# A change to a kernel

A Trainium2 kernel in Tile. Each change is traced through the code before it is run; then its result is given, and at the end why.

## The inputs

From the reference program:

~~~python
D_MODEL = 1024
BATCH = 1
SEQ = 1024
DEPTH = 1
GRID_W = 64
CTX_LEN = 256
D_MIX = D_MODEL
D_SSM = D_MIX // 2
SSM_HEADDIM = 64
SSM_HEADS = D_SSM // SSM_HEADDIM
SSM_STATE = 128
SSM_GROUPS = 2
SSM_CONV = 5
SSD_CHUNK = 128
XBC_DIM = D_SSM + 2 * SSM_GROUPS * SSM_STATE
D_CONV = D_MIX - D_SSM
CONV_WIDTH = 31
IN_COLS = D_SSM + XBC_DIM + 2 * SSM_HEADS + 2 * D_CONV
PEER_HEADS = 8
PEER_KEY_DIM = 256
N_KEYS = 128
N_EXPERTS = N_KEYS * N_KEYS
PEER_TOPK = 16
PEER_BLOCK = 128
EPS = 1e-6
kernel_name = "hymba_ssd_conformer_peer_dit_layer"
_first_inputs = setup_inputs
~~~

The reference program's inputs, by name, type and shape:

~~~text
x: float32 [1, 1024, 1024]
c: float32 [1, 1024]
ctx: float32 [1, 256, 1024]
c_ctx: float32 [1024]
ada_w: float32 [1, 1024, 6144]
ada_b: float32 [1, 6144]
norm1_w: float32 [1, 1024]
norm2_w: float32 [1, 1024]
w_in: float32 [1, 1024, 2576]
ssm_conv_w: float32 [1, 5, 1024]
ssm_conv_b: float32 [1, 1024]
ssm_dt_bias: float32 [1, 2, 8]
ssm_a_log: float32 [1, 2, 8]
ssm_d: float32 [1, 8]
ssm_norm_w: float32 [1, 512]
cfm_conv_w: float32 [1, 31, 512]
cfm_conv_b: float32 [1, 512]
cfm_ln_w: float32 [1, 512]
cfm_ln_b: float32 [1, 512]
w_out: float32 [1, 1024, 1024]
peer_wq: float32 [1, 1024, 2048]
peer_subkeys: float32 [1, 8, 2, 128, 128]
peer_u: float32 [1, 16384, 1024]
peer_v: float32 [1, 16384, 1024]
final_norm_w: float32 [1024]
~~~

## The kernel

This version passes the check below. Parts that the changes do not touch are left out, as marked.

~~~python
import math
from contextlib import ExitStack
import concourse.bass as bass
import concourse.tile as tile
from concourse import mybir
from concourse._compat import with_exitstack
F32 = mybir.dt.float32
F32R = mybir.dt.float32r
BF16 = mybir.dt.bfloat16
I32 = mybir.dt.int32
U32 = mybir.dt.uint32
AF = mybir.ActivationFunctionType
OP = mybir.AluOpType
PSUM = bass.MemoryType.PSUM
DRAM = bass.MemoryType.DRAM
P = 128
D = 1024
KD = D // P
T = 1024
NT = T // P
TC = 256
NTC = TC // P
TA = T + TC
NZ = NT + NTC
GW = 64
ROWS = T // GW
NH = 8
# ... lines 28 to 30 left out
NEXP = 16384
TOPK = 16
EPS = 1e-6
NEG = -3.0e38
# ... lines 35 to 44 stand in the diff
def mm3(nc, out, a, b, n, start=True, stop=True):
    for t, (i, j) in enumerate(((1, 0), (0, 1), (0, 0))):
        for k in range(n):
            nc.tensor.matmul(out, a(k)[i], b(k)[j], start=start and t == 0 and k == 0,
                             stop=stop and t == 2 and k == n - 1)
@with_exitstack
def layer_kernel(ctx, tc, A, dbg=None):
# ... lines 52 to 54 left out
    glob = ctx.enter_context(tc.tile_pool(name="glob", bufs=1))
    small = ctx.enter_context(tc.tile_pool(name="small", bufs=2))
    dram = ctx.enter_context(tc.tile_pool(name="dram", bufs=1, space=DRAM))
    cst = glob.tile([P, 5, P], F32, name="cst")
    nc.sync.dma_start(cst, A["consts"])
# ... lines 60 to 65 stand in the diff
        v = small.tile(shape, F32, name=name + "v")
        s = small.tile(shape, F32, name=name + "s")
        nc.vector.tensor_scalar(v, src, scale, EPS, op0=OP.mult, op1=OP.add)
        nc.scalar.activation(s, v, AF.Sqrt)
        nc.vector.reciprocal(s, s)
        q = small.tile(shape, F32, name=name + "q")
        nc.vector.tensor_tensor(q, s, s, op=OP.mult)
        nc.vector.tensor_tensor(q, q, v, op=OP.mult)
        nc.vector.tensor_scalar(q, q, -0.5, 1.5, op0=OP.mult, op1=OP.add)
        nc.vector.tensor_tensor(dst, q, s, op=OP.mult)
    s2c = glob.tile([P, KD], F32, name="s2c")
    b2c = glob.tile([P, KD], F32, name="b2c")
    n2c = glob.tile([P, KD], F32, name="n2c")
    adab = glob.tile([P, 48], F32, name="adab")
    sc = glob.tile([P, KD, 2], F32, name="sc")
# ... lines 81 to 88 stand in the diff
    cfm = mixp.tile([P, 4, T], F32, name="cfm")
    zs = mixp.tile([P, 4, T], F32, name="zs")
    xsT = mixp.tile([P, 4, TA + 4], F32, name="xsT")
    bc_st = ExitStack()
# ... lines 93 to 96 left out
    gater = mixp.tile([P, D], F32, name="gater")
# ... lines 98 to 102 left out
    lpr = bc_st.enter_context(tc.tile_pool(name="lpr", bufs=2))
    psL = bc_st.enter_context(tc.tile_pool(name="psL", bufs=1, space=PSUM))
    ada = A["ada_w"].rearrange("(k p) n -> p k n", p=P)
    inp = ExitStack()
    psA = inp.enter_context(tc.tile_pool(name="psA", bufs=3, space=PSUM))
# ... lines 108 to 113 left out
    def load(n):
        if n < len(order):
            WT[n] = wp.tile([P, KD, P], F32, name="w", bufs=1)
            nc.sync.dma_start(WT[n], A["w_in_t"][order[n]])
    def split(n):
        if n < len(order):
            w = WT[n]
            WT[n] = wp.tile([P, KD, P], F32R, name="wh"), wp.tile([P, KD, P], F32R, name="wl")
            hi_lo(nc, *WT[n], w, nc.gpsimd)
    def modulate(j):
        sl = slice(T, TA) if j else slice(0, T)
        for k in range(KD):
            src = xc[:, k] if j else xk[k]
# ... lines 127 to 131 left out
    with ExitStack() as st:
# ... lines 133 to 143 left out
        rawp = st.enter_context(tc.tile_pool(name="rawp", bufs=1, side="right"))
        raw = []
        for j in range(8):
            raw.append(rawp.tile([P, KD, 256], F32, name=f"raw{j}"))
# ... lines 148 to 160 left out
        def rows(pm, js):
# ... lines 162 to 164 left out
        def columns(j2, pm):
            rw = lpr.tile([P, KD, P], F32, name="ld")[:2].rearrange("p k n -> p (k n)")
            pT = psB.tile([P, KD, 2], F32, name="pm")
            for j in range(2):
                sl = slice(j * 512, j * 512 + 512)
# ... lines 170 to 174 left out
        pm = psA.tile([2, D], F32, name="pa")
# ... lines 176 to 187 left out
        pm = psA.tile([2, D], F32, name="pa")
        rows(pm, (4, 5))
        prb = psA.tile([P, T], F32, name="pa")
# ... lines 191 to 225 left out
    def modulation():
        nc.sync.dma_start(gater, A["ada_b"][2048:3072].partition_broadcast(P))
        last = []
        def spread(j, wa):
            row, k = j // KD, j % KD
# ... lines 231 to 235 left out
            else:
                nc.vector.scalar_tensor_tensor(wa, pr, 1.0, ident, op0=OP.mult, op1=OP.mult,
                                               accum_out=(b2c if row == 1 else s2c)[:, k:k + 1])
# ... lines 239 to 284 left out
    with ExitStack() as st:
# ... lines 286 to 301 left out
        def project(n, ctx_too):
            wh, wl = WT.pop(n)
            out = psA.tile([P, T], F32, name="pa")
            for half in range(2):
                sl = slice(half * 512, half * 512 + 512)
# ... lines 307 to 310 left out
            sl = slice(T, TA)
            mm3(nc, out_c, lambda k: (wh[:, k], wl[:, k]), lambda k: (h1h[:, k, sl], h1l[:, k, sl]), KD)
            return out, out_c
        def conv31(i, uf):
            u, acc = uf.rearrange("p (r c) -> p r c", c=GW), cfm[:, i].rearrange("p (r c) -> p r c", c=GW)
            half = K31 // 2
            n = GW if i < 2 else ROWS
            for o in range(-half, half + 1):
                if o == 0 or abs(o) >= n:
                    continue
                dst, src = slice(max(0, -o), n - max(0, o)), slice(max(0, o), n + min(0, o))
# ... lines 322 to 332 left out
        def layer_norm():
            yield -1
            pmn = psA.tile([P, T], F32, name="pa")
            for i in range(4):
                for half in range(2):
                    sl = slice(half * 512, half * 512 + 512)
                    nc.tensor.matmul(pmn[:, sl], ones, cfm[:, i, sl], start=i == 0, stop=i == 3)
            yield -1
            pvr = psA.tile([P, T], F32, name="pa")
            for i in range(4):
# ... lines 343 to 346 left out
                for half in range(2):
                    sl = slice(half * 512, half * 512 + 512)
# ... lines 349 to 402 left out
        for n, c in enumerate(order):
# ... lines 404 to 426 left out
            elif c == 20:
                dtT = cp.tile([P, TA], F32, name="t")[:16]
                nc.scalar.activation(dtT[:, :T], p[:16], AF.Copy)
                nc.scalar.activation(dtT[:, T:], pc[:16], AF.Copy)
# ... lines 431 to 433 left out
                queue.append(time_steps(pdt))
                next(queue[-1])
            else:
# ... lines 437 to 443 left out
                nc.scalar.activation(xp[:, 2:T + 2], p, AF.Copy)
                if i < 6:
                    nc.scalar.activation(xp[:, T + 6:T + 6 + TC], pc, AF.Copy)
                nc.scalar.activation(dst, xp[:, 2:2 + m], AF.Copy, scale=cw5[:, i, 2:3])
                queue.insert(min(1, len(queue)), conv5(i, xp, dst, m))
        for q in queue:
            for _ in q:
                pass
# ... lines 452 to 457 left out
        dbg("xsT", xsT)
        dbg("bcT", BT)
        dbg("cT", CT)
# ... lines 461 to 466 stand in the diff
    h2p = sel.enter_context(tc.tile_pool(name="h2p", bufs=1, side="right"))
    h2T = h2p.tile([P, KD, T], F32, name="h2T")
    y = xsT[:, :, :T]
    keys = key_products()
    def step_keys(n):
        for _ in range(n):
            next(keys, None)
    def cols(z):
        return slice(z * P, z * P + P) if z < NT else slice(T + 4 + (z - NT) * P, T + 4 + (z - NT) * P + P)
    with ExitStack() as st:
        s1p = st.enter_context(tc.tile_pool(name="s1p", bufs=1))
        s2p = st.enter_context(tc.tile_pool(name="s2p", bufs=2))
        psS = st.enter_context(tc.tile_pool(name="psS", bufs=2, space=PSUM))
        psG = st.enter_context(tc.tile_pool(name="psG", bufs=1, space=PSUM))
        xn, bn, C, E = {}, {}, {}, {}
        def natural(z):
            ctxz = z >= NT
            xn[z] = (s2p if ctxz else s1p).tile([P, 512], F32, name="xnc" if ctxz else f"xn{z}")
            bn[z] = (s2p if ctxz else s1p).tile([P, 256], F32, name="bnc" if ctxz else f"bn{z}")
            px = psG.tile([P, 4, P], F32, name="pdg")
            for i in range(4):
                nc.tensor.transpose(px[:, i], xsT[:, i, cols(z)], ident)
            nc.scalar.activation(xn[z], px.rearrange("p a b -> p (a b)"), AF.Copy)
            pb = psG.tile([P, 2, P], F32, name="pcb")
            for g in range(2):
                nc.tensor.transpose(pb[:, g], BT[:, g, cols(z)], ident)
            nc.scalar.activation(bn[z], pb.rearrange("p a b -> p (a b)"), AF.Copy)
            if not ctxz:
                nc.gpsimd.tensor_tensor(y[:, :, cols(z)], y[:, :, cols(z)], dcol[:, :, None].to_broadcast([P, 4, P]), op=OP.mult)
        def weigh(z, d):
            xw = s2p.tile([P, NH, HD], F32, name="xw")
# ... lines 498 to 500 left out
        def state(z, d, h, xw):
# ... lines 502 to 508 left out
            else:
                tmp = s2p.tile([P, 512], F32, name="htmp", bufs=1)
# ... lines 511 to 523 left out
        def carried(z, d, h):
            sl = slice(z * P, z * P + P)
# ... lines 526 to 581 left out
        def mask(z):
            em = C[z]
            sl = slice(z * P, z * P + P)
# ... lines 585 to 589 left out
        def within(z):
            em = C.pop(z)
            sl = slice(z * P, z * P + P)
# ... lines 593 to 627 left out
        for _ in keys:
# ... lines 629 to 631 left out
    with ExitStack() as st:
# ... lines 633 to 666 left out
        def first(z):
# ... lines 668 to 675 left out
            hi_lo(nc, cath[:, :4], catl[:, :4], g)
        def multiply(z, half, x1):
            xr, cath, catl = B[z]
            cs = slice(half * 512, half * 512 + 512)
            p = psO.tile([P, 512], F32, name="po")
            for k0 in (4, 0):
                mm3(nc, p, lambda k: (cath[:, k0 + k], catl[:, k0 + k]), lambda k: (woh[:, k0 + k, cs], wol[:, k0 + k, cs]), 4,
                    start=k0 == 4, stop=k0 == 0)
            return p
        def residual(z, half, x1, p):
            cs = slice(half * 512, half * 512 + 512)
            nc.vector.tensor_tensor(x1[:, cs], p, gater[:, cs], op=OP.mult)
            nc.vector.tensor_tensor(x1[:, cs], x1[:, cs], B[z][0][:, cs], op=OP.add)
        def norm2(z, x1):
            xr = B[z][0]
            nc.sync.dma_start(x1_dram[z * P:(z + 1) * P], x1)
            ss = op2.tile([P, 1], F32, name="ss")
            nc.scalar.activation(xr, x1, AF.Square, accum_out=ss)
            rsqrt(r2[:, z:z + 1], ss, 1.0 / D, [P, 1], "r2")
            nc.scalar.activation(xr, x1, AF.Copy, scale=r2[:, z:z + 1])
        def modulate2(z):
            xr = B.pop(z)[0]
            sl = slice(z * P, z * P + P)
            for k4 in range(2):
# ... lines 700 to 703 left out
                for a in range(4):
                    k = k4 * 4 + a
                    if k4:
# ... lines 707 to 714 stand in the diff
        scale(0)
        gated(1)
        for k in (4, 5, 6, 7, 0, 1, 2, 3):
            hi_lo(nc, woh[:, k], wol[:, k], h2T[:, k], nc.gpsimd if k % 2 else None)
# ... lines 719 to 721 left out
        for z in range(NT):
            x1 = op2.tile([P, D], F32, name="x1")
            if z + 1 < NT:
# ... lines 725 to 727 left out
            if z + 1 < NT:
                second(z + 1)
            if z + 2 < NT:
                gated(z + 2)
            p = multiply(z, 1, x1)
            if z + 2 < NT:
                squares(z + 2)
            if z + 1 < NT:
                first(z + 1)
            if z:
                modulate2(z - 1)
            residual(z, 1, x1, p)
            norm2(z, x1)
# ... lines 741 to 757 stand in the diff
        SC, fill = {}, []
# ... lines 759 to 769 stand in the diff
            ps = psQ.tile([P, 512], F32, name="pq")
            for k in range(KD):
                nc.tensor.matmul(ps, h2T[:, k, z * P:(z + 1) * P], m[:, k, hh * 512:hh * 512 + 512],
                                 start=k == 0, stop=k == KD - 1)
                if k % 2 and k < KD - 1:
                    yield
# ... lines 776 to 857 stand in the diff
            yield
            pt = psT.tile([P, 3, P], F32, name="pt")
# ... lines 860 to 866 stand in the diff
                    nc.tensor.matmul(pg[:, j], o2[:, j], o1[:, j], start=True, stop=True)
                return t4, pg
            def store(t4, pg):
                if t4 % 16 == 0:
                    stg[0] = gst.tile([P, P, P // 2], F32, name="stg")
                o = t4 % 16 * 4
# ... lines 873 to 889 stand in the diff
                    for j in range(4):
                        t = t4 * 4 + j
                        nc.scalar.activation(o1[:, j], iot, AF.Abs, bias=tr[:, 0, t:t + 1], scale=-1.0)
                    nc.scalar.activation(o1, o1, AF.Relu, bias=ones[:, 0:1], scale=-1.0)
                return t4, o1, o2
            stg = [None]
            got = [None] * 3
            for t4 in range(P // 4 + 3):
                if got[2]:
                    store(*got[2])
                got = [second(t4) if t4 < P // 4 else None, got[0] and first(*got[0]), got[1] and outer(*got[1])]
                yield
        def natural():
            for z, k4 in [(z, k4) for z in range(ND, NT) for k4 in range(2)]:
                pt = psT.tile([P, 4, P], F32, name="pt")
                for a in range(4):
                    nc.tensor.transpose(pt[:, a], h2T[:, k4 * 4 + a, z * P:(z + 1) * P], ident)
                hn = tp2.tile([P, 4, P], F32, name="o1")
                nc.scalar.activation(hn, pt, AF.Copy)
                nc.sync.dma_start(h2n_dram[(z - ND) * P:(z - ND + 1) * P, k4 * 512:k4 * 512 + 512],
                                  hn.rearrange("p k t -> p (k t)"))
                yield
# ... lines 912 to 970 stand in the diff
                    g = gp.tile([P, D], F32, name="gr")
# ... lines 972 to 992 stand in the diff
                    if e == 0:
# ... lines 994 to 1007 stand in the diff
        class In:
# ... lines 1009 to 1030 stand in the diff
                    nc.scalar.activation(ga[:, half * TH:half * TH + TH], self.pa[half], AF.Gelu)
                nc.vector.tensor_tensor(ga, ga, self.gm.rearrange("p b t -> p (b t)"), op=OP.mult)
                W[self.e] = wpl.tile([P, TD], F32R, name="wh"), wpl.tile([P, TD], F32R, name="wl")
                hi_lo(nc, *W[self.e], ga)
        class Out:
            def __init__(self, g, half, i):
                self.g, self.half, self.i, self.e = g, half, i, g * GE + i
                self.cs = slice(half * 512, half * 512 + 512)
            def load(self):
# ... lines 1040 to 1047 stand in the diff
                if i == 0:
                    Out.pv = [psV.tile([P, 512], F32, name=f"pv{t}") for t in range(ND)]
                wh, wl = W[self.e]
                for t in range(ND):
                    sl = slice(t * P, t * P + P)
# ... lines 1053 to 1083 stand in the diff
            if n + 1 < len(seq):
                seq[n + 1].split()
            x.mm()
            x.post()
        for _ in steps:
# ... lines 1089 to 1095 stand in the diff
    c = np.ascontiguousarray
    def col(a, n):
        return c(a.reshape(n, P).T)
    w_in = i["w_in"][0]
    order = np.concatenate([np.arange(0, 1536), np.arange(1552, 2576)])
    wt = np.zeros((21, P, KD, P), np.float32)
    wt[:20] = w_in[:, order].reshape(KD, P, 20, P).transpose(2, 1, 0, 3)
    wt[20, :, :, :16] = w_in[:, 1536:1552].reshape(KD, P, 16).transpose(1, 0, 2)
    tri = np.arange(P)
    consts = np.stack([np.eye(P), tri[:, None] <= tri[None], tri[:, None] >= tri[None], tri[:, None] < tri[None],
# ... lines 1106 to 1112 stand in the diff
        "norm1_w_c": col(i["norm1_w"][0], KD), "norm2_w_c": col(i["norm2_w"][0], KD), "norm2_w": i["norm2_w"][0],
        "w_in_t": wt,
        "ssm_conv_w_c": c(i["ssm_conv_w"][0].reshape(K5, 8, P).transpose(2, 1, 0)),
        "ssm_conv_b_c": col(i["ssm_conv_b"][0], 8),
        "dt_bias": c(i["ssm_dt_bias"][0].reshape(16)), "a_log": c(i["ssm_a_log"][0].reshape(16)),
        "ssm_d_c": c(np.repeat(i["ssm_d"][0], HD).reshape(4, P).T),
        "ssm_norm_w_c": col(i["ssm_norm_w"][0], 4),
        "cfm_conv_w_c": c(i["cfm_conv_w"][0].reshape(K31, 4, P).transpose(2, 1, 0)),
        "cfm_vec_c": c(np.stack([i["cfm_conv_b"][0], i["cfm_ln_w"][0], i["cfm_ln_b"][0]]).reshape(3, 4, P).transpose(2, 0, 1)),
# ... lines 1122 to 1124 left out
        "peer_u": i["peer_u"][0], "peer_ut": c(i["peer_u"][0].reshape(P, P, KD, P).transpose(0, 3, 2, 1)),
        "peer_v": i["peer_v"][0],
        "final_norm_w": i["final_norm_w"],
    }
def kernel(**inputs):
    import numpy as _np
    import concourse.bacc as _bacc
    from concourse.bass_utils import run_bass_kernel_spmd as _run
# ... lines 1133 to 1138 left out
    aps["out"] = nc.dram_tensor("out_0_dram", (T, D), F32, kind="ExternalOutput").ap()
# ... lines 1140 to 1142 left out
    return r.results[0]["out_0_dram"].reshape(1, T, D)
~~~

## The check

Each version is built for the chip and then run in the instruction-level simulator with its race detector on. The run must end, and the outputs must be finite and agree with the reference within bounds. A version can fail by a data race, a semaphore race, a deadlock, NaN or inf, wrong values, a read of memory that it has not written, or a refusal by the build. The simulator fills memory that was never written with NaN and refuses most reads of bytes that still belong to an earlier tile. Tile gives a tile its slot at its first write; tiles of one tag take their slots in the order in which the code first writes them, while other ready work may be reordered; a deadlock over slots is found when the kernel is built.

## Change 1, to the kernel above

~~~diff
--- before.py
+++ after.py
@@ -35,10 +35,16 @@
 ND = 5
 TD = ND * P
 TH = TD // 2
+NS = 7
 NGB = 5
+IN_US, OUT_US = 18, 11
 GE = 8
-STAIR = [(i, TOPK // (i + 1)) for i in range(TOPK)]
-NCAND = sum(n for _, n in STAIR)
+SUMS = [(0, 1, 0, 16), (1, 2, 0, 8), (2, 3, 0, 5), (3, 4, 0, 4), (4, 5, 0, 3), (5, 8, 0, 2), (8, 16, 0, 1)]
+UPPER = [(0, 1, 0, 8), (1, 2, 0, 4), (2, 4, 0, 2), (4, 8, 0, 1)]
+LOWER = [(0, 1, 8, 16), (1, 2, 4, 8), (2, 3, 2, 5), (3, 4, 2, 4), (4, 5, 1, 3), (5, 8, 1, 2), (8, 16, 0, 1)]
+NCAND, NUP = 50, 20
+def pairs(pieces):
+    return [(i, j) for i0, i1, j0, j1 in pieces for i in range(i0, i1) for j in range(j0, j1)]
 def hi_lo(nc, hi, lo, src, eng=None):
     nc.scalar.activation(hi, src, AF.Copy)
     (eng or nc.vector).tensor_tensor(lo, src, hi.bitcast(F32), op=OP.subtract)
@@ -60,6 +66,8 @@
     ident, upper, lower, lt_s, gt_s = (cst[:, i] for i in range(5))
     ones = glob.tile([P, P], F32, name="ones")
     nc.vector.memset(ones, 1.0)
+    iot = glob.tile([P, P], F32, name="iot")
+    nc.sync.dma_start(iot, A["iota"][:P].partition_broadcast(P))
     epsc = glob.tile([P, 1], F32, name="epsc")
     nc.vector.memset(epsc, EPS)
     def rsqrt(dst, src, scale, shape, name):
@@ -81,8 +89,8 @@
     m_dram = dram.tile([D, 2048], F32, name="m_dram")
     row_dram = dram.tile([1, D], F32, name="row_dram")
     x1_dram = dram.tile([T, D], F32, name="x1_dram")
-    h2_dram = dram.tile([P, KD, TD], F32, name="h2_dram")
     h2n_dram = dram.tile([T - TD, D], F32, name="h2n_dram")
+    sc_dram = dram.tile([NT - NS, 4, P, 512], F32, name="sc_dram")
     g_dram = dram.tile([ND, P, P, P], F32, name="g_dram")
     mix = ExitStack()
     mixp = mix.enter_context(tc.tile_pool(name="mixp", bufs=1))
@@ -461,6 +469,8 @@
     inp.close()
     tops = ctx.enter_context(tc.tile_pool(name="tops", bufs=1, side="right"))
     r2 = tops.tile([P, NT], F32, name="r2")
+    lex = tops.tile([P, NCAND], F32, name="lex")
+    nc.sync.dma_start(lex, A["iota"][P:].partition_broadcast(P))
     gates = tops.tile([P, NT - ND, P], F32, name="gates")
     idx = tops.tile([P, NT - ND, P], I32, name="idx")
     sel = ExitStack()
@@ -707,8 +717,6 @@
                         nc.vector.tensor_scalar(h2T[:, k, sl], pt[:, a], s2c[:, k:k + 1], b2c[:, k:k + 1], op0=OP.mult, op1=OP.add)
                     else:
                         nc.scalar.activation(h2T[:, k, sl], pt[:, a], AF.Identity, bias=b2c[:, k:k + 1], scale=s2c[:, k:k + 1])
-            if z < ND:
-                nc.sync.dma_start(h2_dram[:, :, sl], h2T[:, :, sl])
         gated(0)
         squares(0)
         second(0)
@@ -741,17 +749,124 @@
         modulate2(NT - 1)
     mix.close()
     dbg("h2T", h2T)
+    late = ExitStack()
+    e1 = e2 = hh2 = hl2 = None
+    U = {}
+    def load_u(e):
+        u = e2.tile([P, KD, P], F32, name="u")
+        nc.sync.dma_start(u, A["peer_ut"][e])
+        return u
+    def split_u(u):
+        uh = e2.tile([P, KD, P], F32R, name="uh")
+        ul = e2.tile([P, KD, P], F32R, name="ul")
+        hi_lo(nc, uh, ul, u, nc.gpsimd)
+        return uh, ul
+    def multiply_u(uh, ul, pa):
+        for t, (x, y) in enumerate(((uh, hl2), (ul, hh2), (uh, hh2))):
+            for half in range(2):
+                for k in range(KD):
+                    nc.tensor.matmul(pa[half], x[:, k], y[:, k, half * TH:half * TH + TH],
+                                     start=t == 0 and k == 0, stop=t == 2 and k == KD - 1)
+        return pa
+    def prepare():
+        U[0], U[1] = load_u(0), load_u(1)
+        for k in range(KD):
+            hi_lo(nc, hh2[:, k], hl2[:, k], h2T[:, k, :TD], nc.gpsimd)
+            if k in (2, 5):
+                U[k // 3] = split_u(U[k // 3])
+                U[2 + k // 3] = load_u(2 + k // 3)
+            yield
+        done[0] = multiply_u(*U.pop(0), [psA.tile([P, TH], F32, name="pa") for _ in range(2)])
+    done = {}
+    def select(z, tp, nh, scores, put):
+        def together(chains):
+            for c in zip(*chains):
+                for f in c:
+                    f()
+                yield len(c)
+        def top16(v8, i8, src, tmp):
+            return [lambda: nc.vector.max(v8[:, 0:8], src),
+                    lambda: nc.vector.max_index(i8[:, 0:8], v8[:, 0:8], src),
+                    lambda: nc.vector.match_replace(tmp, v8[:, 0:8], src, NEG),
+                    lambda: nc.vector.max(v8[:, 8:16], tmp),
+                    lambda: nc.vector.max_index(i8[:, 8:16], v8[:, 8:16], tmp)]
+        def stair(eng, src, c, pieces):
+            o = 0
+            for i0, i1, j0, j1 in pieces:
+                w, n = i1 - i0, j1 - j0
+                eng.tensor_tensor(c[:, :, o:o + w * n].rearrange("p h (a b) -> p h a b", b=n),
+                                  src[:, :, 0, i0:i1, None].to_broadcast([P, nh, w, n]),
+                                  src[:, :, 1, None, j0:j1].to_broadcast([P, nh, w, n]), op=OP.add)
+                o += w * n
+        for h0 in range(0, NH, nh):
+            v = tp.tile([P, nh, 2, TOPK], F32, name="v", bufs=1)
+            ix = tp.tile([P, nh, 2, TOPK], U32, name="ix", bufs=1)
+            for hh in range(nh // 2):
+                s = scores(z, h0 // 2 + hh)
+                for q in (0, 1):
+                    for n in together([top16(v[:, 2 * hh + q, p], ix[:, 2 * hh + q, p], s[:, 2 * q + p],
+                                             tp.tile([P, P], F32, name="scr", bufs=2)) for p in range(2)]):
+                        yield 0.2 * n
+            ixf = tp.tile([P, nh, 2, TOPK], F32, name="ixf", bufs=1)
+            nc.vector.tensor_copy(ixf, ix)
+            nc.vector.tensor_scalar(ixf[:, :, 0], ixf[:, :, 0], float(P), None, op0=OP.mult)
+            yield 0.3
+            cand = tp.tile([P, 2, nh, NCAND], F32, name="cand", bufs=1)
+            stair(nc.gpsimd, ixf, cand[:, 1], UPPER + LOWER)
+            stair(nc.vector, v, cand[:, 0], SUMS)
+            yield 1.0
+            best = tp.tile([P, nh, TOPK], F32, name="best", bufs=1)
+            pos = tp.tile([P, nh, TOPK], U32, name="pos", bufs=1)
+            posf = tp.tile([P, nh, TOPK], F32, name="posf", bufs=1)
+            ef, gt = put(z, h0)
+            pend = []
+            def place(n):
+                while len(pend) > n:
+                    q, oh = pend.pop(0)
+                    for i, o in enumerate(oh):
+                        nc.vector.tensor_reduce(ef[:, q, i * 8:i * 8 + 8], o, axis=mybir.AxisListType.X, op=OP.add)
+            for q2 in range(0, nh, 2):
+                for n in together([top16(best[:, q], pos[:, q], cand[:, 0, q], tp.tile([P, NCAND], F32, name="c2", bufs=2))
+                                   for q in (q2, q2 + 1)]):
+                    yield 0.12 * n
+                nc.vector.tensor_copy(posf[:, q2:q2 + 2], pos[:, q2:q2 + 2])
+                for q in (q2, q2 + 1):
+                    oh = tp.tile([P, 8, NUP + NCAND], F32, name="oh").rearrange("p a b -> p (a b)")
+                    oh = [o.rearrange("p (a b) -> p a b", a=8) for o in (oh[:, :8 * NUP], oh[:, 8 * NUP:])]
+                    for i, o in enumerate(oh):
+                        sh = [P, 8, NCAND if i else NUP]
+                        nc.vector.tensor_tensor(o, posf[:, q, i * 8:i * 8 + 8, None].to_broadcast(sh),
+                                                lex[:, None, :sh[2]].to_broadcast(sh), op=OP.is_equal)
+                        nc.gpsimd.tensor_tensor(o, o, cand[:, 1, q, None, :sh[2]].to_broadcast(sh), op=OP.mult)
+                    pend.append((q, oh))
+                    yield 0.7
+                    place(nh // 8)
+                    yield 0.7
+            eb = tp.tile([P, nh, TOPK], F32, name="eb", bufs=1)
+            nc.vector.tensor_tensor(eb, best, best[:, :, 0:1].to_broadcast([P, nh, TOPK]), op=OP.subtract)
+            nc.scalar.activation(eb, eb, AF.Exp)
+            yield 0.2
+            place(0)
+            yield 0.9
+            sm = tp.tile([P, nh], F32, name="sm")
+            nc.vector.tensor_reduce(sm, eb, axis=mybir.AxisListType.X, op=OP.add)
+            nc.vector.reciprocal(sm, sm)
+            nc.vector.tensor_tensor(gt, eb, sm[:, :, None].to_broadcast([P, nh, TOPK]), op=OP.mult)
+            if z >= ND:
+                nc.vector.tensor_copy(idx[:, z - ND, h0 * TOPK:(h0 + nh) * TOPK], ef.rearrange("p h k -> p (h k)"))
+            yield 0.8
+    def heads(t, h0, nh):
+        return t[:, h0 * TOPK:(h0 + nh) * TOPK].rearrange("p (h k) -> p h k", k=TOPK)
     with ExitStack() as st:
-        tp1 = st.enter_context(tc.tile_pool(name="tp1", bufs=1))
         tp2 = st.enter_context(tc.tile_pool(name="tp2", bufs=2))
         spl = st.enter_context(tc.tile_pool(name="spl", bufs=4))
         gst = st.enter_context(tc.tile_pool(name="gst", bufs=2))
-        psQ = st.enter_context(tc.tile_pool(name="psQ", bufs=3, space=PSUM))
         psT = st.enter_context(tc.tile_pool(name="psT", bufs=2, space=PSUM))
         psG = st.enter_context(tc.tile_pool(name="psG2", bufs=3, space=PSUM))
-        iot = tp1.tile([P, P], F32, name="iot")
-        nc.sync.dma_start(iot, A["iota"].partition_broadcast(P))
-        m = tp1.tile([P, KD, 2048], F32, name="m")
+        scr_st = ExitStack()
+        mp = scr_st.enter_context(tc.tile_pool(name="mp", bufs=1, side="right"))
+        psQ = scr_st.enter_context(tc.tile_pool(name="psQ", bufs=3, space=PSUM, side="right"))
+        m = mp.tile([P, KD, 2048], F32, name="m")
         for hh in range(4):
             cs = slice(hh * 512, hh * 512 + 512)
             nc.sync.dma_start(m[:, :, cs], m_dram.rearrange("(k p) n -> p k n", p=P)[:, :, cs])
@@ -759,11 +874,11 @@
         clock = [0.0, 0, 0]
         def tick(us):
             clock[0] += us
-            while clock[1] * 2.2 < clock[0]:
+            while clock[1] < clock[0]:
                 next(ahead, None)
-                clock[1] += 1
-            while clock[2] < clock[0] and (fill or clock[0] < 37):
-                clock[2] += 1.35
+                clock[1] += 1.7
+            while clock[2] < clock[0]:
+                clock[2] += 1.0
                 if fill and next(fill[0], fill) is fill:
                     fill.pop(0)
         def score(z, hh):
@@ -776,82 +891,44 @@
             yield
             SC[z, hh] = spl.tile([P, 4, P], F32, name="s")
             nc.scalar.activation(SC[z, hh].rearrange("p a b -> p (a b)"), ps, AF.Copy)
+            if z >= NS:
+                nc.sync.dma_start(sc_dram[z - NS, hh], SC.pop((z, hh)).rearrange("p a b -> p (a b)"))
         def scores():
-            for z in range(NT):
+            nonlocal e1, e2, psA, hh2, hl2
+            extra = [(z, hh) for z in range(NS, NT) for hh in range(4)]
+            for z in range(NS):
                 for hh in range(4):
+                    while len(SC) > 2:
+                        yield
                     yield from score(z, hh)
+                    if z and hh % 2 and extra:
+                        yield from score(*extra.pop(0))
+            for x in extra:
+                yield from score(*x)
+            for _ in range(2):
+                yield
+            scr_st.close()
+            e1 = late.enter_context(tc.tile_pool(name="e1", bufs=1, side="right"))
+            e2 = late.enter_context(tc.tile_pool(name="e2", bufs=2, side="right"))
+            psA = late.enter_context(tc.tile_pool(name="psE", bufs=3, space=PSUM, side="right"))
+            hh2 = e1.tile([P, KD, TD], F32R, name="hh2")
+            hl2 = e1.tile([P, KD, TD], F32R, name="hl2")
+            yield from prepare()
         ahead = scores()
-        def together(chains, us):
-            for c in zip(*chains):
-                for f in c:
-                    f()
-                tick(us)
-        def top16(v8, i8, src, tmp):
-            return [lambda: nc.vector.max(v8[:, 0:8], src),
-                    lambda: nc.vector.max_index(i8[:, 0:8], v8[:, 0:8], src),
-                    lambda: nc.vector.match_replace(tmp, v8[:, 0:8], src, NEG),
-                    lambda: nc.vector.max(v8[:, 8:16], tmp),
-                    lambda: nc.vector.max_index(i8[:, 8:16], v8[:, 8:16], tmp)]
-        def select(z):
-            v = tp2.tile([P, NH, 2, TOPK], F32, name="v", bufs=1)
-            ix = tp2.tile([P, NH, 2, TOPK], U32, name="ix", bufs=1)
-            for hh in range(4):
-                while (z, hh) not in SC:
-                    next(ahead, None)
-                s = SC.pop((z, hh))
-                for q in (0, 2):
-                    together([top16(v[:, 2 * hh + q // 2, p], ix[:, 2 * hh + q // 2, p], s[:, q + p],
-                                    tp2.tile([P, P], F32, name="scr")) for p in range(2)], 0.4)
-            ixf = tp2.tile([P, NH, 2, TOPK], F32, name="ixf", bufs=1)
-            nc.vector.tensor_copy(ixf, ix)
-            nc.vector.tensor_scalar(ixf[:, :, 0], ixf[:, :, 0], float(P), None, op0=OP.mult)
-            cand = tp2.tile([P, 2, NH, NCAND], F32, name="cand", bufs=1)
-            best = tp2.tile([P, NH, TOPK], F32, name="best", bufs=1)
-            pos = tp2.tile([P, NH, TOPK], U32, name="pos", bufs=1)
-            posf = tp2.tile([P, NH, TOPK], F32, name="posf", bufs=1)
-            ef = tp2.tile([P, NH, TOPK], F32, name="ef", bufs=3)
-            oh = {}
-            def stair(src, c):
-                o = 0
-                for i0, i1, n in [(i, i + 1, n) for i, n in STAIR if n > 2] + [(5, 8, 2), (8, 16, 1)]:
-                    w = i1 - i0
-                    nc.vector.tensor_tensor(c[:, :, o:o + w * n].rearrange("p h (a b) -> p h a b", b=n),
-                                            src[:, :, 0, i0:i1, None].to_broadcast([P, NH, w, n]),
-                                            src[:, :, 1, None, 0:n].to_broadcast([P, NH, w, n]), op=OP.add)
-                    o += w * n
-            def number(q):
-                nc.vector.tensor_reduce(ef[:, q], oh.pop(q), axis=mybir.AxisListType.X, op=OP.add)
-            stair(v, cand[:, 0])
-            stair(ixf, cand[:, 1])
-            for q2 in range(0, NH, 2):
-                together([top16(best[:, q], pos[:, q], cand[:, 0, q], tp2.tile([P, NCAND], F32, name="c2"))
-                          for q in (q2, q2 + 1)], 0.24)
-                nc.vector.tensor_copy(posf[:, q2:q2 + 2], pos[:, q2:q2 + 2])
-                for q in (q2, q2 + 1):
-                    oh[q] = tp2.tile([P, TOPK, NCAND], F32, name="oh")
-                    nc.vector.tensor_tensor(oh[q], posf[:, q, :, None].to_broadcast([P, TOPK, NCAND]),
-                                            iot[:, None, :NCAND].to_broadcast([P, TOPK, NCAND]), op=OP.is_equal)
-                    nc.gpsimd.tensor_tensor(oh[q], oh[q], cand[:, 1, q, None].to_broadcast([P, TOPK, NCAND]), op=OP.mult)
-                    tick(0.9)
-                    if q:
-                        number(q - 1)
-                        tick(0.9)
-            eb = tp2.tile([P, NH, TOPK], F32, name="eb", bufs=1)
-            nc.vector.tensor_tensor(eb, best, best[:, :, 0:1].to_broadcast([P, NH, TOPK]), op=OP.subtract)
-            nc.scalar.activation(eb, eb, AF.Exp)
-            sm = tp2.tile([P, NH], F32, name="sm")
-            nc.vector.tensor_reduce(sm, eb, axis=mybir.AxisListType.X, op=OP.add)
-            nc.vector.reciprocal(sm, sm)
-            gt = gates[:, z - ND] if z >= ND else tp2.tile([P, P], F32, name="gt", bufs=3)
-            nc.vector.tensor_tensor(gt.rearrange("p (h k) -> p h k", k=TOPK), eb,
-                                    sm[:, :, None].to_broadcast([P, NH, TOPK]), op=OP.mult)
-            number(NH - 1)
-            return ef.rearrange("p h k -> p (h k)"), gt
+        def scored(z, hh):
+            while (z, hh) not in SC:
+                next(ahead)
+            return SC.pop((z, hh))
+        EG = {}
+        def put(z, h0):
+            EG[z] = (tp2.tile([P, NH, TOPK], F32, name="ef", bufs=3),
+                     heads(gates[:, 0], 0, NH) if z >= ND else tp2.tile([P, NH, TOPK], F32, name="gt", bufs=3))
+            return EG[z]
         def gate_matrix(z, ef, gt):
-            ei = tp2.tile([P, P], I32, name="ei", bufs=1)
+            e2 = tp2.tile([P, 2, P], F32, name="e2", bufs=1)
+            ei = e2[:, 0].bitcast(I32)
             nc.vector.tensor_copy(ei, ef)
             nc.vector.tensor_scalar(ei, ei, P - 1, None, op0=OP.bitwise_and)
-            e2 = tp2.tile([P, 2, P], F32, name="e2", bufs=1)
             nc.vector.tensor_copy(e2[:, 1], ei)
             nc.vector.tensor_tensor(e2[:, 0], ef, e2[:, 1], op=OP.subtract)
             nc.vector.tensor_scalar(e2[:, 0], e2[:, 0], 1.0 / P, None, op0=OP.mult)
@@ -860,7 +937,9 @@
             for j, src in enumerate((e2[:, 0], e2[:, 1], gt)):
                 nc.tensor.transpose(pt[:, j], src, ident)
             tr = tp2.tile([P, 3, P], F32, name="tr", bufs=1)
+            yield
             nc.scalar.activation(tr, pt, AF.Copy)
+            yield
             def outer(t4, o1, o2):
                 pg = psG.tile([P, 4, P], F32, name="pg")
                 for j in range(4):
@@ -873,17 +952,20 @@
                 nc.scalar.activation(stg[0][:, :, o:o + 4].rearrange("p i t -> p t i"), pg, AF.Copy)
                 if t4 % 16 == 15:
                     t = t4 // 16 * 64
-                    nc.sync.dma_start(g_dram[z, :, :, t:t + 64], stg[0])
+                    n = 8 if z == ND - 1 and t else 1
+                    for i in range(n):
+                        si = slice(i * P // n, (i + 1) * P // n)
+                        nc.sync.dma_start(g_dram[z, :, si, t:t + 64], stg[0][:, si])
             def second(t4):
                 ts = slice(t4 * 4, t4 * 4 + 4)
-                o2 = tp2.tile([P, 4, P], F32, name="o2", bufs=3)
+                o2 = tp2.tile([P, 4, P], F32, name="o2", bufs=4)
                 nc.vector.tensor_tensor(o2, iot[:, None].to_broadcast([P, 4, P]),
                                         tr[:, 1, ts, None].to_broadcast([P, 4, P]), op=OP.is_equal)
                 nc.gpsimd.tensor_tensor(o2, o2, tr[:, 2, ts, None].to_broadcast([P, 4, P]), op=OP.mult)
                 return t4, o2
             def first(t4, o2):
                 o1 = tp2.tile([P, 4, P], F32, name="o1")
-                if t4 % 5 == 2:
+                if t4 % 2 == 0:
                     nc.vector.tensor_tensor(o1, iot[:, None].to_broadcast([P, 4, P]),
                                             tr[:, 0, t4 * 4:t4 * 4 + 4, None].to_broadcast([P, 4, P]), op=OP.is_equal)
                 else:
@@ -912,59 +994,66 @@
         def gate():
             w = gst.tile([P, P, P // 2], F32, name="stg").rearrange("p a b -> p (a b)").rearrange("p (k n) -> p k n", k=KD)
             nc.sync.dma_start(w, ada[:, :, 5120:6144])
-            yield
+            for _ in range(8):
+                yield
             for half in range(2):
                 ab = tp2.tile([P, 4, P], F32, name="o1").rearrange("p a b -> p (a b)")
                 nc.sync.dma_start(ab[:1], A["ada_b"][None, 5120 + half * 512:5632 + half * 512])
                 pg = psG.tile([P, 512], F32, name="pg")
                 for k in range(KD):
-                    nc.tensor.matmul(pg[:1], sc[:, k, 0:1], w[:, k, half * 512:half * 512 + 512], start=k == 0, stop=k == KD - 1)
+                    nc.tensor.matmul(pg[:1], sc[:, k, 0:1], w[:, k, half * 512:half * 512 + 512], start=k == 0, stop=False)
                     if k % 2:
                         yield
-                nc.vector.tensor_tensor(ab[:1], ab[:1], pg[:1], op=OP.add)
-                nc.sync.dma_start(row_dram[:, half * 512:half * 512 + 512], ab[:1])
-        fill.append(natural())
-        for z in range(NT):
-            ef, gt = select(z)
-            if z == 0:
-                fill.append(gate())
+                nc.tensor.matmul(pg[:1], ones[:1, 0:1], ab[:1], start=False, stop=True)
+                row = tp2.tile([P, 4, P], F32, name="o1").rearrange("p a b -> p (a b)")
+                nc.scalar.activation(row[:1], pg[:1], AF.Copy)
+                nc.sync.dma_start(row_dram[:, half * 512:half * 512 + 512], row[:1])
+        fill += [natural(), gate()]
+        for z in range(NS):
+            for us in select(z, tp2, NH, scored, put):
+                tick(us)
             if z < ND:
-                fill.append(gate_matrix(z, ef, gt))
-            else:
-                nc.vector.tensor_copy(idx[:, z - ND], ef)
+                fill.append(gate_matrix(z, *(t.rearrange("p h k -> p (h k)") for t in EG.pop(z))))
         for f in fill:
             for _ in f:
-                pass
+                next(ahead, None)
+        for _ in ahead:
+            pass
         dbg("idx", idx)
         dbg("gates", gates)
-    sel.close()
     with ExitStack() as st:
-        ep1 = st.enter_context(tc.tile_pool(name="ep1", bufs=1))
         ep2 = st.enter_context(tc.tile_pool(name="ep2", bufs=2))
         ep3 = st.enter_context(tc.tile_pool(name="ep3", bufs=3))
-        wpl = st.enter_context(tc.tile_pool(name="wpl", bufs=GE + 2))
+        tp1 = st.enter_context(tc.tile_pool(name="tp1", bufs=1))
+        wpl = st.enter_context(tc.tile_pool(name="wpl", bufs=GE + 1))
         gp = st.enter_context(tc.tile_pool(name="gp", bufs=NGB))
-        psA = st.enter_context(tc.tile_pool(name="psE", bufs=3, space=PSUM))
         psV = st.enter_context(tc.tile_pool(name="psV", bufs=1, space=PSUM))
-        hh2 = ep1.tile([P, KD, TD], F32R, name="hh2")
-        hl2 = ep1.tile([P, KD, TD], F32R, name="hl2")
-        acc = ep1.tile([P, ND, D], F32, name="acc")
+        acc = h2T[:, :ND]
+        h2, ac, fw = (h2T[:, ND + i] for i in range(3))
+        nc.sync.dma_start(fw, A["final_norm_w"].partition_broadcast(P))
+        def norm3(z, a, xt):
+            sf = ep2.tile([P, 2], F32, name="sf", bufs=ND)
+            nc.scalar.activation(xt, a, AF.Square, accum_out=sf[:, 0:1])
+            yield
+            rsqrt(sf[:, 1:2], sf[:, 0:1], 1.0 / D, [P, 1], "rf")
+            yield
+            nc.vector.scalar_tensor_tensor(a, a, sf[:, 1:2], fw, op0=OP.mult, op1=OP.mult)
+            nc.sync.dma_start(A["out"][z * P:(z + 1) * P, :], a)
         def finish(z, a):
             xt = gp.tile([P, D], F32, name="gr")
             nc.sync.dma_start(xt, x1_dram[z * P:(z + 1) * P, :])
             rw = gp.tile([P, D], F32, name="gr")
             nc.sync.dma_start(rw, row_dram[0].partition_broadcast(P))
+            for _ in range(5):
+                yield
             nc.vector.tensor_tensor(a, a, rw, op=OP.mult)
-            nc.sync.dma_start(rw, A["final_norm_w"].partition_broadcast(P))
+            yield
             nc.vector.tensor_tensor(a, a, xt, op=OP.add)
-            sf = ep2.tile([P, 2], F32, name="sf")
-            nc.scalar.activation(xt, a, AF.Square, accum_out=sf[:, 0:1])
-            rsqrt(sf[:, 1:2], sf[:, 0:1], 1.0 / D, [P, 1], "rf")
-            nc.vector.scalar_tensor_tensor(a, a, sf[:, 1:2], rw, op0=OP.mult, op1=OP.mult)
-            nc.sync.dma_start(A["out"][z * P:(z + 1) * P, :], a)
+            yield
+            yield from norm3(z, a, xt)
         def gathered():
             asks = [(t, b, e) for b in range(NT - ND) for t in ("peer_u", "peer_v") for e in range(P)]
-            rows = []
+            rows, done = [], iter(())
             def ask():
                 if asks:
                     t, b, e = asks.pop(0)
@@ -972,21 +1061,28 @@
                     nc.gpsimd.indirect_dma_start(out=g, out_offset=None, in_=A[t],
                                                  in_offset=bass.IndirectOffsetOnAxis(ap=idx[:, b, e:e + 1], axis=0))
                     rows.append(g)
+            nc.sync.dma_start(h2, h2n_dram[:P, :])
             for _ in range(NGB - 2):
                 ask()
             for b in range(NT - ND):
-                h2 = ep1.tile([P, D], F32, name="h2n")
-                nc.sync.dma_start(h2, h2n_dram[b * P:(b + 1) * P, :])
                 act = ep2.tile([P, P], F32, name="act")
+                wv = ep2.tile([P, P], F32, name="wv")
+                def gate(e, n):
+                    for q in range(4):
+                        qs = slice(q * 32, q * 32 + 32)
+                        if e == q * 32 + 36:
+                            nc.scalar.activation(wv[:, qs], act[:, qs], AF.Gelu)
+                        if e == q * 32 + 39:
+                            nc.vector.tensor_tensor(wv[:, qs], wv[:, qs], gates[:, b, qs], op=OP.mult)
                 for e in range(P):
                     ask()
                     g = rows.pop(0)
                     nc.vector.scalar_tensor_tensor(g, g, 1.0, h2, op0=OP.mult, op1=OP.mult, accum_out=act[:, e:e + 1])
+                    gate(e, b)
+                    next(done, None)
                     yield
-                wv = ep2.tile([P, P], F32, name="wv")
-                nc.scalar.activation(wv, act, AF.Gelu)
-                nc.vector.tensor_tensor(wv, wv, gates[:, b], op=OP.mult)
-                ac = ep1.tile([P, D], F32, name="ac")
+                if b + 1 < NT - ND:
+                    nc.sync.dma_start(h2, h2n_dram[(b + 1) * P:(b + 2) * P, :])
                 for e in range(P):
                     ask()
                     g = rows.pop(0)
@@ -994,14 +1090,34 @@
                         nc.vector.tensor_scalar(ac, g, wv[:, 0:1], None, op0=OP.mult)
                     else:
                         nc.vector.scalar_tensor_tensor(ac, g, wv[:, e:e + 1], ac, op0=OP.mult, op1=OP.add)
+                    gate(P + e, b)
                     yield
                 dbg(f"peer{ND + b}", ac)
-                finish(ND + b, ac)
+                done = finish(ND + b, ac)
+            yield from done
         steps = gathered()
         units = [0, 0]
-        def advance(n):
-            units[0] += n
-            while units[1] * NEXP // P * 4 < units[0] * (NT - ND) * 2 * P:
+        SE = {}
+        def bring(z, hh):
+            SE[z, hh] = tp1.tile([P, 4, P], F32, name="s", bufs=2)
+            nc.sync.dma_start(SE[z, hh].rearrange("p a b -> p (a b)"), sc_dram[z - NS, hh])
+        def scored(z, hh):
+            n = z * 4 + hh + 1
+            if n < NT * 4:
+                bring(n // 4, n % 4)
+            return SE.pop((z, hh))
+        def put(z, h0):
+            return tp1.tile([P, 2, TOPK], F32, name="ef"), heads(gates[:, z - ND], h0, 2)
+        def choosing():
+            bring(NS, 0)
+            for z in range(NS, NT):
+                yield from select(z, tp1, 2, scored, put)
+        choice = choosing()
+        def advance(n, us):
+            for _ in range(n):
+                next(choice, None)
+            units[0] += us
+            while units[1] * NEXP // P * (IN_US + 2 * OUT_US) < units[0] * (NT - ND) * 2 * P:
                 next(steps, None)
                 units[1] += 1
         W = {}
@@ -1009,22 +1125,18 @@
             def __init__(self, e):
                 self.e = e
             def load(self):
-                self.u = ep2.tile([P, KD, P], F32, name="u")
-                nc.sync.dma_start(self.u, A["peer_ut"][self.e])
+                if self.e > 3:
+                    U[self.e] = load_u(self.e)
                 self.gm = ep3.tile([P, ND, P], F32, name="gm")
                 nc.sync.dma_start(self.gm, g_dram[:, :, self.e, :].rearrange("b p t -> p b t"))
             def split(self):
-                self.uh = ep3.tile([P, KD, P], F32R, name="uh")
-                self.ul = ep2.tile([P, KD, P], F32R, name="ul")
-                hi_lo(nc, self.uh, self.ul, self.u, nc.gpsimd)
+                if self.e > 2:
+                    U[self.e] = split_u(U[self.e])
             def mm(self):
-                self.pa = [psA.tile([P, TH], F32, name="pa") for _ in range(2)]
-                for t, (x, y) in enumerate(((self.ul, hh2), (self.uh, hl2), (self.uh, hh2))):
-                    for half in range(2):
-                        for k in range(KD):
-                            nc.tensor.matmul(self.pa[half], x[:, k], y[:, k, half * TH:half * TH + TH],
-                                             start=t == 0 and k == 0, stop=t == 2 and k == KD - 1)
-                advance(2)
+                if self.e not in done:
+                    done[self.e] = multiply_u(*U.pop(self.e), [psA.tile([P, TH], F32, name="pa") for _ in range(2)])
+                self.pa = done.pop(self.e)
+                advance(2, IN_US)
             def post(self):
                 ga = ep2.tile([P, TD], F32, name="ga")
                 for half in range(2):
@@ -1040,8 +1152,8 @@
                 self.v = ep2.tile([P, 512], F32, name="v")
                 nc.sync.dma_start(self.v, A["peer_v"][self.e * P:(self.e + 1) * P, self.cs])
             def split(self):
-                self.vh = ep3.tile([P, 512], F32R, name="vh")
-                self.vl = ep3.tile([P, 512], F32R, name="vl")
+                self.vh = ep2.tile([P, 512], F32R, name="vh")
+                self.vl = ep2.tile([P, 512], F32R, name="vl")
                 hi_lo(nc, self.vh, self.vl, self.v)
             def mm(self):
                 i = self.i
@@ -1053,31 +1165,47 @@
                     nc.tensor.matmul(Out.pv[t], wl[:, sl], self.vh, start=i == 0, stop=False)
                     nc.tensor.matmul(Out.pv[t], wh[:, sl], self.vl, start=False, stop=False)
                     nc.tensor.matmul(Out.pv[t], wh[:, sl], self.vh, start=False, stop=i == GE - 1)
-                advance(1)
-            def post(self):
+                self.sum()
+                advance(1, OUT_US)
+            def sum(self):
+                last = self.g == NG - 1
                 if self.i == GE - 1:
                     for t in range(ND):
                         a = acc[:, t, self.cs]
                         if self.g == 0:
                             nc.scalar.activation(a, Out.pv[t], AF.Copy)
+                        elif last and self.half:
+                            nc.vector.tensor_tensor(X[t][:, :512], Out.pv[t], Out.rw[:, self.cs], op=OP.mult)
+                            nc.vector.tensor_tensor(a, a, X[t][:, :512], op=OP.add)
                         else:
                             nc.vector.tensor_tensor(a, a, Out.pv[t], op=OP.add)
+            def post(self):
+                last = self.g == NG - 1
+                if last and self.half and self.i < ND:
+                    t = self.i
+                    if t == 0:
+                        self.rw = Out.rw = e2.tile([P, D], F32, name="u")
+                        nc.sync.dma_start(self.rw, row_dram[0].partition_broadcast(P))
+                    X[t] = e2.tile([P, D], F32, name=("u", "uh", "uh", "ul", "ul")[t])
+                    nc.sync.dma_start(X[t], x1_dram[t * P:(t + 1) * P, :])
+                    nc.gpsimd.tensor_tensor(acc[:, t], acc[:, t], Out.rw, op=OP.mult)
+                    nc.gpsimd.tensor_tensor(acc[:, t], acc[:, t], X[t], op=OP.add)
+        X = {}
         NG = NEXP // P // GE
         seq = [In(i) for i in range(GE)]
         for g in range(NG):
             seq += [Out(g, 0, i) for i in range(GE)]
             if g + 1 < NG:
-                seq += [In((g + 1) * GE + i) for i in range(2)]
+                seq += [In((g + 1) * GE + i) for i in range(1)]
             seq += [Out(g, 1, i) for i in range(GE)]
             if g + 1 < NG:
-                seq += [In((g + 1) * GE + i) for i in range(2, GE)]
+                seq += [In((g + 1) * GE + i) for i in range(1, GE)]
+        for e in (1, 2):
+            if e == 2:
+                U[2] = split_u(U[2])
+            done[e] = multiply_u(*U.pop(e), [psV.tile([P, 512], F32, name=f"pv{2 * e - 2 + i}")[:, :TH] for i in range(2)])
         for x in seq[:2]:
             x.load()
-        for k in range(KD):
-            hf2 = ep2.tile([P, TD], F32, name="ga")
-            nc.sync.dma_start(hf2, h2_dram[:, k])
-            hi_lo(nc, hh2[:, k], hl2[:, k], hf2)
-        seq[0].split()
         for n, x in enumerate(seq):
             if n + 2 < len(seq):
                 seq[n + 2].load()
@@ -1089,7 +1217,11 @@
             pass
         for z in range(ND):
             dbg(f"peer{z}", acc[:, z])
-            finish(z, acc[:, z])
+        ends = [norm3(z, acc[:, z], X[z]) for z in range(ND)]
+        while ends:
+            ends = [f for f in ends if next(f, f) is not f]
+    late.close()
+    sel.close()
 def layout(inputs):
     import numpy as np
     i = {k: np.asarray(v) for k, v in inputs.items()}
@@ -1106,7 +1238,7 @@
                        tri[:, None] > tri[None]], 1).astype(np.float32)
     return {
         "consts": consts,
-        "iota": np.arange(P).astype(np.float32),
+        "iota": np.array([*range(P), *(pairs(SUMS).index(x) for x in pairs(UPPER + LOWER))], np.float32),
         "x": c(i["x"][0]), "xT": c(i["x"][0].T), "ctx": c(i["ctx"][0]), "ctxT": c(i["ctx"][0].T),
         "cc": c(np.stack([i["c"][0], i["c_ctx"]], 1).reshape(KD, P, 2).transpose(1, 0, 2)),
         "ada_w": i["ada_w"][0], "ada_b": i["ada_b"][0], "ada_b_c": col(i["ada_b"][0], 48),
~~~

### Trace

1. The hunks in order:
- Constants: `NS = 7`, `IN_US, OUT_US`, and `SUMS`/`UPPER`/`LOWER` replace `STAIR`.
- `iot` moves to `glob`.
- `h2_dram` is dropped and `sc_dram` added.
- `lex` joins `tops`.
- `select` becomes a generator with `scores` and `put` passed in.
- `late`, `e1`, `e2` and `psE` open inside `scores()`.
- `gate_matrix` gains yields.
- `gate()` adds its bias by matmul.
- The expert phase keeps `acc`, `h2`, `ac` and `fw` in `h2T`.
- `norm3`/`finish` become generators.
- `choosing` selects the last block late.
- `Out.sum`/`Out.post` fold in the residual.
- `layout` lengthens `iota`.

2. Do the candidate tables agree with 50 and 20? `SUMS` gives 16+8+5+4+3+6+8 = 50. `UPPER` gives 8+4+4+4 = 20. `LOWER` gives 8+4+3+2+2+3+8 = 30. `layout` builds 128 + 50 values, `iot` takes `[:P]` and `lex` takes `[P:]`. An entry of rank below 8 needs (i+1)(j+1) ≤ 8, and `UPPER` holds all of these: row 2 and row 3 keep two, rows 4 to 7 keep one. The one-hot for the first eight ranks over 20 columns therefore suffices.

3. Does `scores()` stall against `scored`? It yields while `len(SC) > 2`, and `scored` calls `next(ahead)` only while its key is missing. Keys for z < 7 are produced and consumed in the same order, so whenever three keys are held the wanted one is among them. Block 7 is popped at once into `sc_dram`: `SC.pop((z, hh))` under `if z >= NS`. Four `extra` items exist, taken at z = 1 and z = 2 on odd `hh`. `spl` has four slots and at most three or so are held. No cycle appears.

4. Do the PSUM banks fit after the switch? psT 2 + psG2 3 + psQ 3 = 8. `scr_st.close()` precedes `psE` with 3, so 8 again. In the expert phase psE 3 + psV 5 = 8. `pa` is [128, 320] fp32, 1280 bytes, within one bank. On the right side of SBUF, `mp` closes before `e1` and `e2`, and `late.close()` precedes `sel.close()`, which is last-in first-out.

5. Now `put`, which hands out the gate destination. In the first phase:
`heads(gates[:, 0], 0, NH) if z >= ND else tp2.tile(...)`.
The loop is `for z in range(NS)`, z = 0..6, with ND = 5. For z = 0..4 it is a `gt` tile. For z = 5 it is `gates[:, 0]`. For z = 6 it is again `gates[:, 0]`. The removed line had `gates[:, z - ND]`, which gave column block 1 for z = 6. So block 6 overwrites block 5's gates, while `idx[:, z - ND, ...]` still goes to 0 and then 1.

6. Does anything else write `gates[:, 1]`? The second-phase `put` returns `heads(gates[:, z - ND], h0, 2)`, but `choosing` runs `for z in range(NS, NT)`, so only z = 7 and column block 2. `select` writes only through `gt`: `nc.vector.tensor_tensor(gt, eb, ...)`. The tile is made by `gates = tops.tile([P, NT - ND, P], ...)` with no memset printed. The printed lines leave `gates[:, 1]`, 512 bytes per partition, unwritten.

7. Is it read? In `gathered`, `gate(e, b)` runs `nc.vector.tensor_tensor(wv[:, qs], wv[:, qs], gates[:, b, qs], op=OP.mult)`. For b = 0 the first read is at e = 39, finite but holding block 6's gates. For b = 1 at e = 39 it reads `gates[:, 1, 0:32]`, then the other three quarters at 71, 103 and P + 7. These bytes were never written in this tile. `dbg("gates", gates)` would read the whole tile even sooner, but the body of `dbg` is left out.

8. What would those bytes hold? `tops` opens on the right side of SBUF after `inp.close()`. Earlier `rawp`, also on the right side, held eight tiles of 8 KiB per partition, so the bytes may be an older tile's or never written. Either way the read itself is of data this tile does not have. If NaN came through, it would enter `wv`, then `ac`, then the output, but the read comes first.

9. Remaining places. Is `gates[:, 2]` traced before its use? `choice` needs roughly 24 steps per head pair, about 96 in all, advanced by 1 or 2 per unit of `seq`, which has 384 units, while `b = 2` starts two thirds of the way through the gather. It closes there.

10. Does `gp` with five slots lock when `finish` takes `xt` and `rw`? Three rows are outstanding, so a further `ask` must have a slot back. The oldest row's VectorE product depends on no later gather and runs on another engine, so that slot comes free.

11. Are `done[1]` and `done[2]` safe in psV? They take `pv0..pv3`, read by `In(1).post` and `In(2).post`; the first `Out` allocates `pv` after all eight `In`, in code order. The GpSimd products in `Out.post` touch `acc`, `Out.rw` and `X[t]`, all SBUF, so the Trainium skill's ban on GpSimd access to PSUM is kept; the `Out.pv` reads in `sum` are on VectorE and ScalarE.

12. `gate()` gets its bias by `nc.tensor.matmul(pg[:1], ones[:1, 0:1], ab[:1], start=False, stop=True)`: K = 1, into the group started at k = 0, over the same columns. The accumulation rule of the Trainium skill's PSUM page is met.

13. Weighing: two effects come from one line. Block 5 gets block 6's gates, which is finite but wrong, seen only in the final comparison. Block 6's gates are read unwritten, on every schedule, during the run. The unwritten read is met first, so the forecast is a refused or uninitialised read, with NaN in the output as the nearest alternative.

Verdict before the run: it reads memory that it has not written, or goes out of bounds (chance of passing: 2 in 100).

### Result

The version read memory that it had not written, or went out of bounds.

~~~text
RuntimeError: Attempt to read data for sbuf tensor gates_2213 (id: 167) accessed memory that's potentially conflicting with
  - h1l_342 (line 210, id: 58)
~~~

## Trying a fix

Step 5 found this fault and step 7 its read. The message's tensor `gates_2213` is the `gates` tile of `tops`, whose column block 1 stays unwritten because `put` names block 0 for z = 6; `h1l_342` is the earlier tile whose bytes lie there. The repair must index by `z - ND`.

~~~diff
--- before.py
+++ after.py
@@ -923,5 +923,5 @@
         def put(z, h0):
             EG[z] = (tp2.tile([P, NH, TOPK], F32, name="ef", bufs=3),
-                     heads(gates[:, 0], 0, NH) if z >= ND else tp2.tile([P, NH, TOPK], F32, name="gt", bufs=3))
+                     heads(gates[:, z - ND], 0, NH) if z >= ND else tp2.tile([P, NH, TOPK], F32, name="gt", bufs=3))
             return EG[z]
         def gate_matrix(z, ef, gt):
~~~

With `z - ND`, z = 5 and z = 6 write column blocks 0 and 1, and the later `put` writes block 2, so every block is written before `gathered` reads it. No tile, slot or byte is added. The remaining risk is a second fault hidden behind the first, for example in the order of the `gp` slots, or a `dbg` read of `gates` before block 2 is written; the latter is likely inert in the check. Chance of passing: 88 in 100.

The patched version passed the check.

The run confirms that the one changed index removes the refused read; the patched version was not run on a chip. The patch cures the fault: z = 5 and z = 6 now write column blocks 0 and 1. It gives up no overlap and no part of the change, and the second-phase `put` already used `z - ND`, so no other printed place needs mending. The forecast's remark on `dbg` guesses at a left-out body.

## Why change 1 failed

The rule that decides the case is the one stated with the check: most reads of bytes that still belong to an earlier tile are refused. Before the change, `gates[:, z - ND]` in `select` served every z from ND up, so each block that `gathered` reads had its writer.

The message does not name the reading instruction; the product in `gathered` is likely, unless the left-out body of `dbg` reads `gates` sooner. A chip would compute wrong values too (not run): by the code, block 5 takes block 6's gates, and block 6 takes whatever those bytes hold.

The trace in hindsight. The forecast before the first run was right. Step 5 decided it, by running z = 5 and z = 6 through `put`; steps 6 and 7 then showed that block 1 has no printed writer and a sure reader at b = 1.

Step 8 guessed at the earlier occupant through `rawp`; the message names another tile. Step 7 rightly set `dbg` aside as left out. In the patched version block 2 is still unwritten at `dbg("gates", gates)`, and that version passed, which speaks against `dbg` as the first reader without settling it. Step 1 is loose on one point: `late` is made before `select`, and only its pools are opened inside `scores()`.

Step 5's second effect, block 5's gates overwritten, is absent from the patched version, since the same line cures it. The passing run also agrees, in the simulator, with the closings of steps 3, 4 and 10 on stalls, banks and `gp` slots; it settles nothing about a chip.

To carry over. When a routine shared by several phases gets its result's destination from a callback, run each phase's loop range through that phase's index. Check that the slices together cover every block the consumer reads, and that none is overwritten with another block's result before it is read.
